# A change to a kernel

A Trainium2 kernel in raw Bass for eight cores. Each change is traced through the code before it is run; then its result is given, and at the end why.

## The inputs

From the reference program:

~~~python
D_MODEL = 1024
BATCH = 1
SEQ = 2048
DEPTH = 1
MIX_WIDTH = D_MODEL
CONV_WIDTH = MIX_WIDTH // 2
SSM_WIDTH = MIX_WIDTH - CONV_WIDTH
CONV_KERNEL = 31
SSM_GROUP = 16
SSM_GROUPS = SSM_WIDTH // SSM_GROUP
SSM_STATE = 64
IN_COLS = 2 * CONV_WIDTH + SSM_WIDTH
FFN_HIDDEN = ((8 * D_MODEL + 3 * 256 - 1) // (3 * 256)) * 256
DT_MIN = 1e-3
DT_MAX = 1e-1
NORM_EPS = 1e-6
kernel_name = "hybrid_conformer_s5_parallel_encoder"
_drawn_inputs = setup_inputs
def setup_inputs(seed: int = 0) -> dict:
    key = jax.random.key(seed)
    ks = jax.random.split(key, 24)
    f32 = jnp.float32
    L2 = (DEPTH, 2)
    def nrm(k, shape, scale):
        return jax.random.normal(k, shape, f32) * scale
    def gain(k, shape):
        return 1.0 + 0.05 * jax.random.normal(k, shape, f32)
    n_idx = jnp.arange(SSM_STATE, dtype=f32)
    a_im_base = jnp.broadcast_to(math.pi * n_idx, L2 + (SSM_GROUPS, SSM_STATE))
    return {
        "x": jax.random.normal(ks[0], (BATCH, SEQ, D_MODEL), f32),
        "mix_norm_pre": gain(ks[1], (DEPTH, D_MODEL)),
        "mix_norm_post": gain(ks[2], (DEPTH, D_MODEL)),
        "w_in": nrm(ks[3], (DEPTH, D_MODEL, IN_COLS), D_MODEL ** -0.5),
        "conv_dw_w": nrm(ks[4], (DEPTH, CONV_KERNEL, CONV_WIDTH), CONV_KERNEL ** -0.5),
        "conv_dw_b": nrm(ks[5], (DEPTH, CONV_WIDTH), 0.02),
        "conv_ln_g": gain(ks[6], (DEPTH, CONV_WIDTH)),
        "conv_ln_b": nrm(ks[7], (DEPTH, CONV_WIDTH), 0.02),
        "ssm_a_re": -0.5 + 0.01 * jax.random.normal(ks[8], L2 + (SSM_GROUPS, SSM_STATE), f32),
        "ssm_a_im": a_im_base + 0.01 * jax.random.normal(ks[9], L2 + (SSM_GROUPS, SSM_STATE), f32),
        "ssm_log_dt": jax.random.uniform(ks[10], L2 + (SSM_GROUPS,), f32, math.log(DT_MIN), math.log(DT_MAX)),
        "ssm_b_re": nrm(ks[11], L2 + (SSM_GROUPS, SSM_STATE, SSM_GROUP), (2 * SSM_GROUP) ** -0.5),
        "ssm_b_im": nrm(ks[12], L2 + (SSM_GROUPS, SSM_STATE, SSM_GROUP), (2 * SSM_GROUP) ** -0.5),
        "ssm_c_re": nrm(ks[13], L2 + (SSM_GROUPS, SSM_GROUP, SSM_STATE), (2 * SSM_STATE) ** -0.5),
        "ssm_c_im": nrm(ks[14], L2 + (SSM_GROUPS, SSM_GROUP, SSM_STATE), (2 * SSM_STATE) ** -0.5),
        "ssm_d": nrm(ks[15], (DEPTH, SSM_WIDTH), 1.0),
        "ssm_glu_w": nrm(ks[16], (DEPTH, SSM_WIDTH, SSM_WIDTH), SSM_WIDTH ** -0.5),
        "ssm_glu_b": nrm(ks[17], (DEPTH, SSM_WIDTH), 0.02),
        "w_out": nrm(ks[18], (DEPTH, MIX_WIDTH, D_MODEL), MIX_WIDTH ** -0.5),
        "ffn_norm_pre": gain(ks[19], (DEPTH, D_MODEL)),
        "ffn_norm_post": gain(ks[20], (DEPTH, D_MODEL)),
        "ffn_w_gate": nrm(ks[21], (DEPTH, D_MODEL, FFN_HIDDEN), D_MODEL ** -0.5),
        "ffn_w_up": nrm(ks[22], (DEPTH, D_MODEL, FFN_HIDDEN), D_MODEL ** -0.5),
        "ffn_w_down": nrm(ks[23], (DEPTH, FFN_HIDDEN, D_MODEL), FFN_HIDDEN ** -0.5),
    }
def setup_inputs(seed=0):
    import zlib
    import numpy as np
    out = dict(_drawn_inputs(seed))
    spreads = {}
    factors = {'conv_ln_b': 4.017,
     'ssm_a_re': 200.0,
     'ssm_glu_b': 8.0,
     'ssm_a_im': 34.608,
     'ssm_log_dt': 37.296,
     'ssm_b_re': 48.248,
     'ssm_b_im': 48.28,
     'ssm_c_re': 47.488,
     'ssm_c_im': 48.432}
    for name, (base, spread) in spreads.items():
        noise = np.random.default_rng([zlib.crc32(name.encode()), seed]).standard_normal(out[name].shape)
        drawn = base * np.exp(spread * noise) if base else spread * noise
        out[name] = __import__('jax').numpy.asarray(drawn.astype(out[name].dtype))
    for name, factor in factors.items():
        out[name] = (out[name] * factor).astype(out[name].dtype)
    return out
~~~

## The kernel

This version passes the check below. Parts that the changes do not touch are left out, as marked.

~~~python
import math
from contextlib import ExitStack
import concourse.bass as bass
from concourse import mybir
F32 = mybir.dt.float32
F32R = mybir.dt.float32r
I32 = mybir.dt.int32
ALU = mybir.AluOpType
ACT = mybir.ActivationFunctionType
P = 128
CORES = 8
EPS = 1e-6
# ... lines 13 to 15 left out
CH = 8
GQ = 8
# ... lines 18 to 21 left out
HALO = 16
UB = 512
# ... lines 24 to 35 left out
def hybrid_encoder(nc, t):
# ... lines 37 to 39 left out
    TOK, D = x_own.shape
    KD = D // P
    NT = TOK // P
    TAPS, CT = CONV_TAPS, D // 2 // P
    CW = CT * P
    G, H = GROUPS, GROUP
    NP_ = P // 2
    T = x_rows.shape[0]
    NC = T // CH
    OC = TOK // CH
    RC = NC - OC
    NSUP = RC // SUP
    NBLK = T // UB
    CIN = TOK + 2 * HALO
# ... lines 54 to 76 left out
    with ExitStack() as ctx:
        def sb(name, shape, dt=F32, scope=ctx):
            return scope.enter_context(nc.sbuf_tensor(name, shape, dt))
        def sem(name):
            return ctx.enter_context(nc.semaphore(name))
        def sems(name, n):
            return [sem(f"{name}{i}") for i in range(n)]
        def over(*layouts):
            made, sizes = [], []
            for layout in layouts:
                size = 0
                with ExitStack() as scope:
                    for name, shape, *dt in layout:
                        made.append(scope.enter_context(nc.sbuf_tensor(name, shape, *(dt or [F32]))))
                        size += -(-math.prod(shape[1:]) // 8) * 8
                sizes.append(size)
            sb("under_" + layouts[0][0][0], [P, max(sizes)])
            return made
        ident = sb("ident", [P, P])
        mean_w = sb("mean_w", [P, P])
# ... lines 97 to 119 left out
        epsc = sb("epsc", [P, 1])
# ... lines 121 to 137 left out
        u_own = sb("u_own", [P, G, OC])
# ... lines 139 to 143 left out
        br_t = cst[:, 0:3 * G].rearrange("p (g n) -> p g n", n=OC // RUN - 1)
        pt = sb("pt", [P, GQ, H, CH])
        sup = sb("sup", [P, 2, G, NSUP])
        b_in, own_rstd, m_in, sg = over(
            [("b_in", [P, 2, G, H])], [("own_rstd", [P, CIN])], [("m_in", [P, CH, P])],
            [("sg", [P, CT, TOK])])
        sw, gp_mix, gp_ffn = over([("sw", [P, 2, G, OC + 1])], [("gp_mix", [P, D]), ("gp_ffn", [P, D])])
        pv, pvi, pw, g12, t1, t2, chunk_pw, _, ci_t, cr_t, xb, z_ch = over(
# ... lines 152 to 154 left out
            [("xb", [P, NT, D]), ("z_ch", [P, CT, TOK])])
        g1, g2 = g12[:, 0:G * H], g12[:, G * H:2 * G * H]
        gg_even, bb, pe, s_sb, z_tok = over(
            [("gg_even", [P, 2, GQ, H, CH]), ("bb", [P, 2, G, H]), ("pe", [P, 2, G, CH])],
            [("s_sb", [P, 2, 2, GQ, PAIR])],
            [("z_tok", [P, G // GR, P])])
        gg = lambda q: (gg_even, gg_odd)[q % 2]
# ... lines 162 to 174 stand in the diff
        raw_landed = sems("raw_landed", RAW)
        raw_used = sems("raw_used", RAW)
        w_landed = sems("w_landed", XPB)
        c_landed = sems("c_landed", CT)
        shifted = sems("shifted", SLOTS)
        whi_done, split_done, used = sems("whi_done", RING), sems("split_done", RING), sems("used", RING)
        x_hi_done, x_lo_done, x_used = sems("x_hi_done", XR), sems("x_lo_done", XR), sems("x_used", XR)
        rows_landed = sems("rows_landed", 2)
        names = """table_loaded small_in w_first x_first consts_in ident_zero ident_ready pool_consts row_squares hid_up squares std_ready diag_made
# ... lines 184 to 192 stand in the diff
        s = {n: sem(n) for n in names.split()}
        u_landed = sems("u_landed", 2)
        def freed(n):
            kind, i = stream[n]
            step = 2 * i + 1
            if kind == "x":
                if step < KD:
                    return x_used[step % XR], step // XR + 1
                return x_lo_done[step % XR], (step - KD) // XR + 1
# ... lines 202 to 211 left out
        def done(i):
            if i < W_FFN:
                return s["conv_rows_done"], i - (W_FFN - RING) + 1
            return used[i % RING], (i - W_FFN) // RING + 1
        out_slot = lambda k: (W_FFN + k) % RING
        def weights_of_u_used(kk):
            step = STEPS - KD + 2 * kk + 1
# ... lines 219 to 224 left out
        def _(sp):
            def store_u(b):
                for m in range(CT):
                    sp.wait_ge(s["u_evac"], CT * b + m + 1)
                    sp.dma_start(u_d[b, m * GQ:(m + 1) * GQ].rearrange("g h j c -> (g h) (j c)"), u_st[:, m, :])\
                        .then_inc(s["u_stored"], 16)
            def load_u(unit):
                pair, q = divmod(unit, QUARTERS)
                sp.wait_ge(s["u_stored"], 16 * CT * 2 * (pair + 1))
                if unit >= 2:
                    sp.wait_ge(s["st_ready"], 4 * (unit - 1))
                for half in range(2):
                    sp.dma_start(u_sb[:, unit % 2, :, half * BC:(half + 1) * BC],
                                 u_d[2 * pair + half, q * GQ:(q + 1) * GQ].rearrange("g h j c -> (h j) g c"))\
                        .then_inc(u_landed[unit % 2], 16)
            def load_own_u():
                sp.dma_start(u_own[:], u_d[0, :, :, :, 0:OC].rearrange("g h j c -> (h j) g c"))\
                    .then_inc(s["u_own_in"], 16)
# ... lines 243 to 257 left out
            def load_toeplitz(q):
                sp.wait_ge(s["lag0_stored"], 16 * QUARTERS)
                if q:
                    sp.wait_ge(s["m_laid"], q)
                else:
                    sp.wait_ge(s["own_normed"], KD)
                for j in range(CH):
                    sp.dma_start(m_in[:, j], t_d[q, :, CH - 1 - j:2 * CH - 1 - j].rearrange("h j n -> h j n"))\
                        .then_inc(s["m_landed"], 16)
            def shift_columns(c):
                sp.wait_ge(s["c_done"], c + 1)
                if c >= SLOTS:
                    sp.wait_ge(s["conv_pe"], c - SLOTS + 1)
                for by in range(SH):
                    for q in range(SH):
                        sp.dma_start(cin_sh[by * LANES:(by + 1) * LANES, c % SLOTS, q, :],
                                     cin[q * LANES:(q + 1) * LANES, c, TAP0 + by:TAP0 + by + SPAN])\
                            .then_inc(shifted[c % SLOTS], 16)
            def load_residual():
                sp.wait_ge(s["scanned"], QUARTERS)
                for n in range(NT):
                    sp.dma_start(xb[:, n, :], x_own[n * P:(n + 1) * P, :]).then_inc(s["xb_landed"], 16)
                sp.wait_ge(s["xy_laid"], 2 * QUARTERS)
                for gain, n in ((gp_mix, "mix_norm_post"), (gp_ffn, "ffn_norm_post")):
                    sp.dma_start(gain[:], t[n][0].partition_broadcast(P)).then_inc(s["gp_in"], 16)
            load = lambda to, of: sp.dma_start(to, of).then_inc(s["consts_in"], 16)
            def load_w(kk):
                sp.dma_start(w_s[:, kk, :], w_units[W_U + kk]).then_inc(w_landed[kk], 16)
            def load_out_c(k):
                slot = out_slot(k)
                sp.wait_ge(*weights_of_u_used(slot))
                sp.dma_start(w_c[:, slot, :], w_units[W_OUT_C + k]).then_inc(c_landed[k], 16)
            def load_out_s(k):
                slot = out_slot(k)
                sp.wait_ge(s["conv_pe"], CT)
                sp.dma_start(w_s[:, slot, :], w_units[W_OUT_S + k]).then_inc(w_landed[slot], 16)
            beside = {("x", 0): (lambda: load_w(1),), ("x", 1): (lambda: load_w(2),),
                      ("x", 2): (lambda: load_w(3),),
                      ("x", 3): (lambda: load(b_in[:], t["s5_b"][:]), lambda: load(cc[:, 0:2], t["s5_c"][:]),
                                 lambda: load(dd[:].rearrange("p g h -> p (g h)"), t["s5_d"][:])),
                      ("x", 10): (lambda: store_u(0),), ("x", 13): (lambda: store_u(1), lambda: load_u(0), lambda: load_u(1)),
                      ("x", 15): (lambda: load_u(2), lambda: store_u(2)), ("w", 4): (lambda: load_u(3),),
# ... lines 300 to 311 stand in the diff
            for n, (kind, i) in enumerate(stream):
                units = x_units if kind == "x" else w_units
                if n >= RAW:
                    sp.wait_ge(*freed(n - RAW))
# ... lines 316 to 321 left out
            for n in range(2 * NT):
                cols = slice(n % 2 * 512, (n % 2 + 1) * 512)
                sp.wait_ge(s["rows_added"], 2 * NT + n + 1)
                sp.dma_start(out[n // 2 * P:(n // 2 + 1) * P, cols], xb[:, n // 2, cols]).then_inc(s["out_stored"], 16)
            sp.wait_ge(s["out_stored"], 32 * NT)
        def gg_product(engine, q, o, n, c):
            qg = slice(GQ * q, GQ * q + GQ)
            shape = [P, GQ, H, CH]
            return engine.tensor_tensor(o, pe[:, n, qg, :].unsqueeze(2).broadcast_to(shape),
                                        bb[:, c, qg, :].unsqueeze(3).broadcast_to(shape), ALU.mult)
        whole = slice(0, P)
        def step(engine, link_, cur, prev, level, gs, o, b1, b2, shape):
            pr = qr_t[:, level:level + 1, gs]
            pi = qi_t[:, level, :, gs]
            if len(shape) == 4:
                pr, pi = pr.unsqueeze(3), pi.unsqueeze(3)
            link_(engine.tensor_tensor(b1, prev, pr.broadcast_to(shape), ALU.mult), False)
            link_(engine.tensor_tensor(b2, prev[:, ::-1], pi.broadcast_to(shape), ALU.mult))
# ... lines 340 to 342 left out
        def fold_unit(engine, link_, unit, b1, b2, levels):
# ... lines 344 to 347 left out
            if levels[0] == LEVELS - 1:
                engine.wait_ge(s["st_evac"], st_evacs(2 * unit + 1, 1))
            for level in levels:
                half = n << level
                cur, prev = runs[:, :, :, SUP * n - half:], runs[:, :, :, SUP * n - 2 * half:SUP * n - half]
                of = lambda a: a.rearrange("p a g n -> p a (g n)")[:, :, 0:GQ * half]\
# ... lines 354 to 372 left out
        def low_part(engine, i):
            n = place["w", i]
            engine.wait_ge(whi_done[i % RING], splits(i))
            engine.tensor_tensor(w_lo[:, i % RING, :], raw[:, n % RAW, :], w_hi[:, i % RING, :].bitcast(F32),
                                 ALU.subtract).then_inc(split_done[i % RING], 1)
# ... lines 378 to 392 left out
        def _(pool):
            split_lo = lambda i: low_part(pool, i)
            pool.memset(ident[:], 0.0).then_inc(s["ident_zero"], 1)
# ... lines 396 to 398 left out
            pool.memset(mean_w[:], 1.0 / CW).then_inc(s["pool_consts"], 1)
            pool.memset(epsc[:], EPS).then_inc(s["pool_consts"], 1)
# ... lines 401 to 412 left out
            def chain(ins):
                chained[0] += 1
                ins.then_inc(s["pool_chain"], 1)
                pool.wait_ge(s["pool_chain"], chained[0])
# ... lines 417 to 470 left out
            def carry_powers():
# ... lines 472 to 481 left out
                fwd, bwd = slice(0, NP_), slice(NP_, P)
                for to, of in ((cr_t, ci_t[:, 0]), (ci_t[:, 0], ci_t[:, 1])):
                    for parts, slots, at in ((fwd, slice(0, NSUP), 0), (bwd, slice(4, NSUP), 0), (bwd, slice(0, 4), 3)):
                        n = slots.stop - slots.start
                        of_sup = mask[parts, slots].unsqueeze(1).broadcast_to([NP_, G, n])
                        product(to[parts, :, at:at + n], of[parts, :, slots], of_sup)
# ... lines 488 to 490 left out
            pool.wait_ge(s["step_powers"], 1)
# ... lines 492 to 494 left out
            pool.sem_inc(s["powers_made"], 1)
            start_powers()
            carry_powers()
            pool.sem_inc(s["powers_made"], 1)
            pool.wait_ge(s["lane_ready"], 1)
            pool.wait_ge(s["lag0_stored"], 16 * QUARTERS)
            pool.wait_ge(s["u_evac"], CT * NBLK)
            shape = [P, STRIDES * SH, LANES]
# ... lines 503 to 516 stand in the diff
                split_lo(i)
        @block.scalar
        def _(act):
            def scale_w(n):
                i, cols = n // 2, slice(n % 2 * UB, (n % 2 + 1) * UB)
                act.wait_ge(*((s["w_first"], 16) if n == 0 else (w_landed[i], 16)))
                act.activation(w_s[:, i, cols], w_s[:, i, cols], ACT.Copy, scale=g_mix[:, n:n + 1])\
                    .then_inc(s["scaled_done"], 1)
                act.wait_ge(s["scaled_done"], n + 1)
                act.activation(w_hi[:, i, cols], w_s[:, i, cols], ACT.Copy).then_inc(whi_done[i], 1)
            def split_hi(i):
# ... lines 528 to 530 left out
                act.activation(w_hi[:, i % RING, :], raw[:, n % RAW, :], ACT.Copy).then_inc(whi_done[i % RING], 1)
            def x_hi_step(n):
                at = place["x", n // 2]
                act.wait_ge(raw_landed[at % RAW], 16 * (at // RAW + 1))
                if n >= KD + XR:
                    act.wait_ge(x_used[n % XR], n // XR)
                act.activation(x_hi[:, n % XR, :], raw[:, at % RAW, n % 2 * UB:(n % 2 + 1) * UB], ACT.Copy)\
# ... lines 538 to 552 left out
            def copy_bc(i):
# ... lines 554 to 556 left out
                act.activation(rstd_bc[:], ps[:, 4, :], ACT.Copy).then_inc(s["bc_copied"], 1)
            def evacuate_u(b, tiles=range(CT)):
                if b:
                    act.wait_ge(s["u_stored"], 16 * CT * b)
                for m in tiles:
# ... lines 562 to 566 left out
                    act.activation(u_st[:, m, :], ps[:, m, :], ACT.Copy).then_inc(s["u_raw"], 1)
            def evacuate_e(q):
                for r in range(4):
                    act.wait_ge(s["et_ready"], 4 * q + r + 1)
                    g0 = GQ * q + 4 * (r % 2)
                    act.activation(ef[:, r // 2, g0:g0 + 4, :], ps[:, 6 + r % 2, :].rearrange("p (g n) -> p g n", g=4),
                                   ACT.Copy).then_inc(s["e_evac"], 1)
# ... lines 574 to 584 left out
            def evacuate_states(r):
# ... lines 586 to 589 left out
                if unit >= 2:
                    act.wait_ge(s["folded"], unit - 1)
# ... lines 592 to 594 left out
                for ri in range(2):
                    act.wait_ge(s["st_ready"], 2 * r + ri + 1)
# ... lines 597 to 600 left out
                    act.activation(to[0:NP_], far[0:NP_], ACT.Copy).then_inc(s["st_evac"], 1)
                    act.activation(to[NP_:P, :, ::-1, ::-1], far[NP_:P], ACT.Copy).then_inc(s["st_evac"], 1)
                    if first:
                        act.activation(sw[0:NP_, ri, g_own, 1:OC + 1], v[0:NP_, :, 0:OC], ACT.Copy)\
                            .then_inc(s["st_evac"], 1)
                        act.activation(sw[NP_:P, ri, g_own, OC:0:-1], v[NP_:P, :, 0:OC], ACT.Copy)\
                            .then_inc(s["st_evac"], 1)
# ... lines 608 to 614 left out
            def load_columns():
                act.wait_ge(s["squares"], 4 * NBLK)
# ... lines 617 to 619 left out
            def load_table(func, col):
                act.activation(std[:, col:col + 1], epsc[:, 0:1], func).then_inc(s["table_loaded"], 1)
# ... lines 622 to 650 left out
            def gate_conv(m):
                i = W_VG + 2 * m + 1
                act.wait_ge(*direct_done(i))
                if m >= 2:
                    act.wait_ge(s["c_done"], m - 1)
                act.activation(sig[:, m % 2, :], ps[:, 2 * (m % 2) + 1, 0:CIN], ACT.Sigmoid)\
                    .then_inc(s["sig_done"], 1)
            def lay_m(q):
                if q == 0:
                    act.wait_ge(s["conv_pe"], CT)
                act.wait_ge(s["m_landed"], 16 * CH * (q + 1))
                act.activation(m_sb[:, GQ * q:GQ * q + GQ, :].rearrange("p g (h j) -> p g h j", j=CH),
                               m_in[:].rearrange("p j (g h) -> p g h j", g=GQ), ACT.Copy).then_inc(s["m_laid"], 1)
            def evacuate_conv(c):
                act.wait_ge(s["conv_pe"], c + 1)
                act.activation(cv[:, c, :], ps[:, 4 + c % 2, 0:TOK], ACT.Identity,
                               bias=conv_b[:, c:c + 1]).then_inc(s["conv_done"], 1)
            def lay_xy(q):
                gs = slice(GQ * q, GQ * q + GQ)
                act.wait_ge(s["scanned"], q + 1)
                act.activation(x_y[0:NP_, :, gs, :], sw[0:NP_, :, gs, 0:OC], ACT.Copy).then_inc(s["xy_laid"], 1)
                act.activation(x_y[NP_:P, :, gs, :], sw[NP_:P, :, gs, OC - 1::-1], ACT.Copy).then_inc(s["xy_laid"], 1)
# ... lines 673 to 680 left out
            evacuate_conv(1)
            gate_conv(3)
            evacuate_states(12)
            evacuate_conv(2)
# ... lines 685 to 705 stand in the diff
            lay_xy(1)
            lay_m(3)
            load_table(ACT.Gelu_apprx_tanh, 11)
# ... lines 709 to 715 left out
            act.activation(z_by_j[:, 0:CH // 2], ps[:, 6, :].rearrange("p (j k c) -> p j k c", j=CH // 2, k=CT),
                           ACT.Copy).then_inc(s["z_placed"], 1)
            load_table(ACT.Sigmoid, 12)
            for k in range(CT):
                act.wait_ge(s["glu_ready"], 2 * (k // 2) + 2)
                act.activation(sg[:, k, :], ps[:, 4 + k // 2, (k % 2) * TOK:(k % 2 + 1) * TOK], ACT.Sigmoid,
                               bias=glu_b[:, k:k + 1]).then_inc(s["gate_done"], 1)
            load_table(ACT.Sqrt, 14)
            for i in (W_FFN, W_FFN + 1):
                split_hi(i)
            def rms_of_product(n, col, bank, before, ready, made):
                for a in range(2):
                    act.wait_ge(*made[a])
                    act.activation(sinks[n][:, a * 512:(a + 1) * 512], ps[:, bank + a, :], ACT.Square,
# ... lines 730 to 754 left out
            for m in range(FT):
# ... lines 756 to 759 left out
                act.activation(act_t[:, m % 2, :], ps[:, 2 * (m % 2), 0:TOK], ACT.Silu).then_inc(s["silu_h"], 1)
# ... lines 761 to 769 left out
        def _(v):
            made = [0]
            def link(ins, wait=True):
                made[0] += 1
                ins.then_inc(s["dve_chain"], 1)
                if wait:
                    v.wait_ge(s["dve_chain"], made[0])
# ... lines 777 to 797 left out
            def low_x(n):
                at = place["x", n // 2] % RAW
                v.wait_ge(x_hi_done[n % XR], (n - KD) // XR + 1)
                v.tensor_tensor(x_lo[:, n % XR, :], raw[:, at, n % 2 * UB:(n % 2 + 1) * UB],
                                x_hi[:, n % XR, :].bitcast(F32), ALU.subtract).then_inc(x_lo_done[n % XR], 1)
            def low_w(n):
                i, cols = n // 2, slice(n % 2 * UB, (n % 2 + 1) * UB)
                v.wait_ge(whi_done[i], n % 2 + 1)
                v.wait_ge(x_used[n % XR], n // XR + 1)
                v.tensor_tensor(w_lo[:, i, cols], w_s[:, i, cols], w_hi[:, i, cols].bitcast(F32),
                                ALU.subtract).then_inc(split_done[i], 1)
# ... lines 809 to 867 left out
            def discretise_3():
# ... lines 869 to 878 left out
                v.sem_inc(s["step_powers"], 1)
# ... lines 880 to 885 left out
            def add_d():
                v.wait_ge(s["cq_ready"], 6)
                v.wait_ge(s["lag0_ready"], 1)
                v.tensor_tensor(l0[:].rearrange("p q g h -> p (q g h)"), ps[0:H, 5, :],
                                dd[:].rearrange("p g h -> p (g h)"), ALU.add).then_inc(s["l_evac"], 1)
# ... lines 891 to 904 left out
            def output_matrices(q, ri):
# ... lines 906 to 908 left out
                else:
                    v.wait_ge(s["st_ready"], 4 * (QUARTERS + q - 2 + 1))
                for product in range(3 * ri, 3 * ri + 3):
                    f_part(v, link, q, product, pt[:])
                if ri:
                    v.sem_inc(s["f_ready"], 1)
# ... lines 915 to 922 left out
            def scale_u(i):
                v.wait_ge(s["bc_copied"], i + 1)
                for m in range(CT):
                    v.wait_ge(s["u_raw"], CT * i + m + 1)
                    v.tensor_tensor(u_st[:, m, :], u_st[:, m, :], rstd_bc[:], ALU.mult).then_inc(s["u_evac"], 1)
# ... lines 928 to 932 left out
            def left_rstd():
                v.wait_ge(s["bc_copied"], NBLK)
# ... lines 935 to 949 left out
            def fold_rest(unit):
                sum_unit(v, link, unit, t1[:], t2[:])
                v.sem_inc(s["folded"], 1)
            def scan_runs(steps):
                v.wait_ge(s["st_evac"], st_evacs(ROUNDS // 2 - 1, 1))
# ... lines 955 to 967 left out
            def scan_quarter(q):
# ... lines 969 to 979 left out
                link(v.tensor_tensor(b1, b1, b2, ALU.add))
                link(v.tensor_reduce(sw[:, :, gs, 0], b1, mybir.AxisListType.X, ALU.add))
                b1, b2 = scratch_of(2, GQ, OC // RUN - 1)
                shape = [P, 2, GQ, OC // RUN - 1]
                first = sw[:, :, gs, 0:1]
                to = sw[:, :, gs, RUN:OC:RUN]
                link(v.tensor_tensor(b1, first.broadcast_to(shape), br_t[:, gs].unsqueeze(1).broadcast_to(shape), ALU.mult),
                     False)
                link(v.tensor_tensor(b2, first[:, ::-1].broadcast_to(shape), bi_t[:, :, gs], ALU.mult))
                link(v.tensor_tensor(b1, b1, b2, ALU.add))
                link(v.tensor_tensor(to, to, b1, ALU.add))
                b1, b2 = scratch_of(2, GQ, OC // RUN, RUN - 1)
                shape = [P, GQ, OC // RUN, RUN - 1]
                runs = sw[:, :, gs, 0:OC].rearrange("p a g (i k) -> p a g i k", k=RUN)
                first, to = runs[:, :, :, :, 0:1], runs[:, :, :, :, 1:RUN]
                for ri in range(2):
                    link(v.tensor_tensor(b1[:, ri], first[:, ri].broadcast_to(shape),
                                         ar_t[:, gs, 1:RUN].unsqueeze(2).broadcast_to(shape), ALU.mult), False)
                for ri in range(2):
                    link(v.tensor_tensor(b2[:, ri], first[:, 1 - ri].broadcast_to(shape),
                                         ai_t[:, ri, gs, 1:RUN].unsqueeze(2).broadcast_to(shape), ALU.mult), ri == 1)
                flat = lambda b: b.rearrange("p a b c d -> p (a b c d)")
                link(v.tensor_tensor(flat(b1), flat(b1), flat(b2), ALU.add))
                for ri in range(2):
                    link(v.tensor_tensor(to[:, ri], to[:, ri], b1[:, ri], ALU.add), ri == 1)
                v.sem_inc(s["scanned"], 1)
            def gate_conv(m):
# ... lines 1007 to 1012 stand in the diff
            v.tensor_reduce(lane[:], ident[:].rearrange("p (b n) -> p n b", b=SH), mybir.AxisListType.X, ALU.add)\
                .then_inc(s["lane_ready"], 1)
            discretise_1()
# ... lines 1016 to 1050 left out
            v.wait_ge(s["powers_made"], 1)
# ... lines 1052 to 1062 left out
            fold_rest(0)
            fold(1)
            low_x(30)
            fold_rest(1)
# ... lines 1067 to 1072 left out
            fold_rest(2)
            fold(3)
            fold_rest(3)
            gate_conv(0)
            scan_runs(range(1, RUN // 2))
            gate_conv(1)
            scan_runs(range(RUN // 2, RUN))
# ... lines 1080 to 1087 stand in the diff
            fold(5)
# ... lines 1089 to 1098 stand in the diff
            fold(7)
            fold_rest(7)
            scan_quarter(3)
            v.wait_ge(s["zt_ready"], 2)
# ... lines 1103 to 1108 left out
            def residual(n, col, bank, gain, before, ready, last=False):
                halves = [slice(a * 512, (a + 1) * 512) for a in range(2)]
                def with_gain(a):
                    v.wait_ge(s["row_squares"], before + a + 1)
                    if a == 0:
                        v.tensor_scalar(part[:, col:col + 1], ssq[:, 2 * col:2 * col + 1], 1.0 / D, EPS, ALU.mult, ALU.add)\
# ... lines 1115 to 1121 left out
                link(v.reciprocal(rstd[:, col:col + 1], std[:, col:col + 1]))
                for a, cols in enumerate(halves):
# ... lines 1124 to 1126 left out
                    v.scalar_tensor_tensor(out=xb[:, n, cols], in0=tmp[:, n, cols], scalar=rstd[:, col:col + 1],
                                           in1=xb[:, n, cols], op0=ALU.mult, op1=ALU.add).then_inc(s["rows_added"], 1)
# ... lines 1129 to 1154 left out
        def _(pe_):
# ... lines 1156 to 1208 left out
            def project_u(n):
# ... lines 1210 to 1213 left out
                pe_.wait_ge(x_lo_done[n % XR], (n - KD) // XR + 1)
                for m in range(CT):
                    if kd == 0 and b:
                        pe_.wait_ge(s["u_raw"], CT * (b - 1) + m + 1)
                    cols = u_cols(kd, m)
# ... lines 1219 to 1241 left out
            def chunk_states(r):
# ... lines 1243 to 1246 left out
                for ri in range(2):
                    if r:
                        pe_.wait_ge(s["st_evac"], st_evacs(r - 1, ri))
# ... lines 1250 to 1252 left out
                    last.then_inc(s["st_ready"], 1)
# ... lines 1254 to 1275 left out
            def project_columns(i, bank, first):
                direct_ready(i)
                w = raw[:, place["w", i] % RAW, :].rearrange("p (k m) -> p k m", k=KD)
                for k in range(KD):
                    if first:
                        pe_.wait_ge(s["own_normed"], k + 1)
                    last = pe_.matmul(ps[:, bank, 0:CIN], w[:, k], cols[:, k, :], start=k == 0, stop=k == KD - 1)
                last.then_inc(direct_done(i)[0], 1)
            def value_gate(m, w):
                if m >= 2:
                    pe_.wait_ge(s["c_done"], m - 1)
                elif m == 1:
                    pe_.wait_ge(s["u_raw"], CT * NBLK)
                elif m == 0:
                    pe_.wait_ge(s["u_raw"], CT * (NBLK - 1) + 2)
                project_columns(W_VG + 2 * m + w, 2 * (m % 2) + w, m == 0 and w == 0)
            def convolve(c):
                if c == 0:
                    pe_.wait_ge(s["bc_copied"], NBLK)
                    pe_.wait_ge(s["l_evac"], 1)
                elif c >= 2:
                    pe_.wait_ge(s["conv_done"], c - 1)
                pe_.wait_ge(s["taps_laid"], c + 1)
                pe_.wait_ge(shifted[c % SLOTS], 16 * SH * SH * (c // SLOTS + 1))
                for j in range(STRIDES):
                    for q in range(SH):
                        last = pe_.matmul(ps[q * LANES:(q + 1) * LANES, 4 + c % 2, 0:TOK],
# ... lines 1303 to 1313 stand in the diff
            value_gate(1, 0)
            chunk_states(8)
            value_gate(1, 1)
            chunk_states(9)
# ... lines 1318 to 1322 left out
            value_gate(3, 0)
            convolve(1)
            value_gate(3, 1)
            chunk_states(12)
# ... lines 1327 to 1336 stand in the diff
                    toks = slice(n * P, (n + 1) * P)
                    halves = by_halves and n == NT - 1
                    steps = sorted(((a, j) for j in range(len(units)) for a in range(2)),
                                   key=lambda step: step if halves else step[::-1])
                    for a, j in steps:
# ... lines 1342 to 1346 left out
                        cols = slice(a * 512, (a + 1) * 512)
                        last = split_product(ps[:, base + 2 * n + a, :],
                                             (w_hi[:, i % RING, cols], w_lo[:, i % RING, cols]),
# ... lines 1350 to 1356 left out
            def conv_rows(k):
                pe_.wait_ge(c_landed[k], 16)
                pe_.wait_ge(s["silu_done"], k + 1)
                for n in range(NT):
                    for a in range(2):
                        last = pe_.matmul(ps[:, 2 * n + a, :], cv[:, k, n * P:(n + 1) * P], w_c[:, out_slot(k), a * 512:(a + 1) * 512],
                                          start=k == 0, stop=False)
                last.then_inc(s["conv_rows_done"], 1)
            def ssm_rows():
                for n in range(NT):
                    for k in range(CT):
# ... lines 1368 to 1373 left out
                        if n == NT - 1:
                            last.then_inc(s["ssm_rows_done"], 1)
                    if n == 0:
                        last.then_inc(s["mixed_ready"], 1)
            pe_.wait_ge(s["st_evac"], st_evacs(ROUNDS - 1, 1))
            pe_.wait_ge(s["u_own_in"], 16)
            def y_round(r):
                q = r // 2
                pe_.wait_ge(s["xy_laid"], 2 * (q + 1))
                pe_.wait_ge(s["f_ready"], q + 1)
                pe_.wait_ge(s["m_laid"], q + 1)
                place_, g0 = f_at[q]
                quad = lambda n: ps[OC * n:OC * (n + 1), 4 + r // 4, r % 4 * P:(r % 4 + 1) * P]
                for n in range(GR):
                    pe_.matmul(quad(n), u_own[:, GR * r + n, :], m_sb[:, GR * r + n, :], start=True, stop=False)
                for ri in range(2):
                    for n in range(GR):
                        g = GR * r + n
                        last = pe_.matmul(quad(n), x_y[:, ri, g, :], place_[:, ri, g0 + g % GQ, :], start=False,
# ... lines 1393 to 1395 left out
            def transpose_z():
                pe_.wait_ge(s["z_done"], 2)
                z = z_tok[:].rearrange("p r (h j) -> p j (r h)", j=CH)
                for j in range(CH):
# ... lines 1400 to 1405 stand in the diff
            for r in range(G // GR):
                y_round(r)
            transpose_z()
            for m in range(CT):
# ... lines 1410 to 1412 left out
                outs = slice((m % 2) * P, (m % 2 + 1) * P)
                for k in range(CT):
                    if m == 0 and k == 0:
                        pe_.wait_ge(s["z_placed"], 2)
                    last = pe_.matmul(ps[:, 4 + m // 2, (m % 2) * TOK:(m % 2 + 1) * TOK], w[:, k, outs], z_ch[:, k, :],
# ... lines 1418 to 1420 left out
            for n in range(NT):
                pe_.wait_ge(s["x1_ready"], n + 1)
                for bank in range(4):
                    for k in (bank, bank + 4):
                        at = k // 4 * TOK + n * P
# ... lines 1426 to 1432 left out
            for m in range(FT):
                if m >= 2:
                    pe_.wait_ge(s["hid_made"], m - 1)
                for w in range(2):
                    project(W_FFN + 2 * m + w, 2 * (m % 2) + w, TOK, (lambda k: pe_.wait_ge(s["lo2_done"], k + 1)) if m == 0 and w == 0 else None)
# ... lines 1438 to 1510 left out
~~~

## The check

Each version is built for the chip and then run in the instruction-level simulator with its race detector on. The run must end, and the outputs must be finite and agree with the reference within bounds. A version can fail by a data race, a semaphore race, a deadlock, NaN or inf, wrong values, a read of memory that it has not written, or a refusal by the build. The simulator fills memory that was never written with NaN and refuses most reads of bytes that still belong to an earlier tile.

## Change 1, to the kernel above

~~~diff
--- before.py
+++ after.py
@@ -162,13 +162,14 @@
         u_sb = sb("u_sb", [P, 2, GQ, PAIR])
         rows, x_cols, cin, cv, sig = over([("rows", [P, 2, D])], [("x_cols", [P, KD, CIN])],
                                           [("cin", [P, CT, CIN]), ("cv", [P, CT, TOK]), ("sig", [P, 2, CIN])])
-        x_hi, x_lo, power_tmp, bi_t, _, u_st, t_hi, t_lo, cols, x_y = over(
+        x_hi, x_lo, power_tmp, bi_t, _, u_st, t_hi, t_lo, cols, x_y, _, less_mean, minus_mean = over(
             [("x_hi", [P, XR, UB], F32R), ("x_lo", [P, XR, UB], F32R),
              ("power_tmp", [P, 2, P]), ("bi_t", [P, 2, G, OC // RUN - 1]), ("beside_t", [P, 64]), ("u_st", [P, CT, UB])],
             [("t_hi", [P, KD, TOK], F32R), ("t_lo", [P, KD, TOK], F32R)],
-            [("cols", [P, KD, CIN]), ("x_y", [P, 2, G, OC])])
+            [("cols", [P, KD, CIN]), ("x_y", [P, 2, G, OC]), ("where_bi_t", [P, 256]), ("less_mean", [P, P]),
+             ("minus_mean", [P, P])])
         sq = cin[:, :, 0:TOK]
-        ln_std, ln_mean, ln_rstd = sig[:, 0, 0:TOK], sig[:, 1, 0:TOK], sig[:, 1, 0:TOK]
+        ln_std, ln_rstd = sig[:, 0, 0:TOK], sig[:, 1, 0:TOK]
         z_by_j = z_ch[:].rearrange("p k (c j) -> p j k c", j=CH)
         ps = ctx.enter_context(nc.psum_tensor("ps", [P, 8, 512], F32))
         bank2 = lambda b: ps[:, b:b + 2, :].rearrange("p a n -> p (a n)")
@@ -184,9 +185,9 @@
             bc_ready bc_copied u_ready u_raw u_evac u_stored dve_chain act_chain angle_ready trig_ready scaled_done
             gg_made et_ready e_evac cq_zero cq_ready l_ready l_raw lt_ready lf_done lag0_ready l_evac t_stored t_placed lag0_stored
             m_landed m_laid columns_in own_rstd own_normed
-            u_own_in st_ready st_evac folded sig_done c_done lane_ready taps_laid conv_pe conv_done mean_ready mean_copied
-            dev_done conv_rows_done ssm_rows_done
-            sq_done var_ready lstd_ready lrstd_ready norm_done silu_done step_powers pool_chain powers_made scanned xy_laid f_ready
+            u_own_in st_ready st_evac folded sig_done c_done lane_ready taps_laid conv_pe conv_done less_mean_ready dev_made
+            conv_rows_done ssm_rows_done
+            sq_done var_ready lstd_ready norm_done silu_done step_powers pool_chain powers_made scanned xy_laid f_ready
             y_ready z_done zt_ready z_placed glu_ready gate_done s_done
             xb_landed gp_in mixed_ready mix_std x1_std tmp_made rows_added x1_ready part_ready
             tp2_ready hi2_done lo2_done silu_h hid_made hid_hi_done down_ready ffn_std out_stored"""
@@ -300,12 +301,12 @@
                       ("w", 6): (load_own_u, store_responses),
                       ("w", 7): (store_lag0, lambda: store_u(3), lambda: load_u(4), lambda: load_u(5)),
                       ("w", 10): (lambda: shift_columns(0),), ("w", 11): (lambda: shift_columns(1),),
-                      ("w", 12): (lambda: load_u(6), lambda: load_out_c(0)),
-                      ("w", 13): (lambda: shift_columns(2), lambda: load_out_c(1)),
-                      ("w", 22): (lambda: load_out_c(2), lambda: load_u(7)),
-                      ("w", 23): (lambda: shift_columns(3), lambda: load_toeplitz(0), lambda: load_out_c(3),
-                                  lambda: load_toeplitz(1), *(lambda k=k: load_out_s(k) for k in range(CT)),
-                                  lambda: load_toeplitz(2), lambda: load_toeplitz(3), load_residual)}
+                      ("w", 12): (lambda: load_u(6), lambda: shift_columns(2)),
+                      ("w", 13): (lambda: load_u(7), lambda: shift_columns(3), lambda: load_toeplitz(0),
+                                  *(lambda k=k: load_out_c(k) for k in range(CT))),
+                      ("w", 22): (lambda: load_toeplitz(1),),
+                      ("w", 23): (lambda: load_toeplitz(2), lambda: load_toeplitz(3),
+                                  *(lambda k=k: load_out_s(k) for k in range(CT)), load_residual)}
             sp.dma_start(w_s[:, 0, 0:UB], w_units[W_U][:, 0:UB]).then_inc(s["w_first"], 16)
             sp.dma_start(raw[:, 0, 0:UB], x_units[0][:, 0:UB]).then_inc(s["x_first"], 16)
             sp.dma_start(w_s[:, 0, UB:D], w_units[W_U][:, UB:D]).then_inc(w_landed[0], 16)
@@ -503,14 +504,10 @@
             for c in range(CT):
                 pool.tensor_tensor(taps[:, c], conv_w[:, c].unsqueeze(2).broadcast_to(shape),
                                    lane[:].unsqueeze(1).broadcast_to(shape), ALU.mult).then_inc(s["taps_laid"], 1)
-            pool.wait_ge(s["mean_copied"], 1)
-            for k in range(CT):
-                pool.tensor_tensor(cv[:, k, :], cv[:, k, :], ln_mean, ALU.subtract).then_inc(s["dev_done"], 1)
-            pool.wait_ge(s["lrstd_ready"], 1)
-            pool.wait_ge(s["dev_done"], CT)
-            for k in range(CT):
-                pool.wait_ge(s["sq_done"], k + 1)
-                pool.tensor_tensor(cv[:, k, :], cv[:, k, :], ln_rstd, ALU.mult).then_inc(s["norm_done"], 1)
+            pool.wait_ge(s["u_stored"], 16 * CT * NBLK)
+            pool.tensor_scalar(minus_mean[:], mean_w[:], -1.0, None, ALU.mult).then_inc(s["less_mean_ready"], 1)
+            pool.wait_ge(s["less_mean_ready"], 1)
+            pool.tensor_tensor(less_mean[:], ident[:], minus_mean[:], ALU.add).then_inc(s["less_mean_ready"], 1)
             pool.wait_ge(s["ssm_rows_done"], CT)
             pool.wait_ge(s["x1_ready"], NT)
             for i in range(W_FFN, NW):
@@ -685,21 +682,19 @@
             evacuate_states(13)
             evacuate_conv(3)
             load_table(ACT.Sqrt, 9)
-            act.wait_ge(s["mean_ready"], 1)
-            act.activation(ln_mean, ps[:, 0, 0:TOK], ACT.Copy).then_inc(s["mean_copied"], 1)
+            lay_m(0)
             for k in range(CT):
-                act.wait_ge(s["dev_done"], k + 1)
-                act.activation(sq[:, k, :], cv[:, k, :], ACT.Square).then_inc(s["sq_done"], 1)
+                act.wait_ge(s["dev_made"], k + 1)
+                act.activation(sq[:, k, :], ps[:, k, 0:TOK], ACT.Square).then_inc(s["sq_done"], 1)
             act.wait_ge(s["var_ready"], 1)
-            act.activation(ln_std, ps[:, 0, TOK:2 * TOK], ACT.Sqrt, bias=epsc[:, 0:1]).then_inc(s["lstd_ready"], 1)
+            act.activation(ln_std, ps[:, 4, 0:TOK], ACT.Sqrt, bias=epsc[:, 0:1]).then_inc(s["lstd_ready"], 1)
             evacuate_states(14)
-            lay_m(0)
+            lay_m(1)
             evacuate_states(15)
             lay_xy(0)
-            lay_m(1)
             load_table(ACT.Silu, 10)
             for k in range(CT):
-                act.wait_ge(s["norm_done"], k + 1)
+                act.wait_ge(s["norm_done"], k // 2 + 1)
                 act.activation(cv[:, k, :], cv[:, k, :], ACT.Silu, scale=ln_g[:, k:k + 1], bias=ln_b[:, k:k + 1])\
                     .then_inc(s["silu_done"], 1)
             lay_m(2)
@@ -1007,6 +1002,12 @@
                 v.wait_ge(s["sig_done"], m + 1)
                 v.tensor_tensor(cin[:, m, :], ps[:, 2 * (m % 2), 0:CIN], sig[:, m % 2, :], ALU.mult)\
                     .then_inc(s["c_done"], 1)
+            def normalise_conv():
+                v.wait_ge(s["lstd_ready"], 1)
+                link(v.reciprocal(ln_rstd, ln_std))
+                for k in (0, 2):
+                    v.tensor_tensor(cv[:, k:k + 2, :], ps[:, k:k + 2, 0:TOK],
+                                    ln_rstd.unsqueeze(1).broadcast_to([P, 2, TOK]), ALU.mult).then_inc(s["norm_done"], 1)
             v.wait_ge(s["pool_consts"], 3)
             v.wait_ge(s["ident_ready"], 1)
             v.wait_ge(s["small_in"], 16)
@@ -1080,8 +1081,8 @@
             gate_conv(2)
             local_starts()
             fold(4)
+            fold_rest(4)
             gate_conv(3)
-            fold_rest(4)
             v.wait_ge(s["powers_made"], 2)
             scan_quarter(0)
             output_matrices(2, 0)
@@ -1089,10 +1090,9 @@
             fold_rest(5)
             scan_quarter(1)
             output_matrices(2, 1)
+            normalise_conv()
             fold(6)
             fold_rest(6)
-            v.wait_ge(s["lstd_ready"], 1)
-            v.reciprocal(ln_rstd, ln_std).then_inc(s["lrstd_ready"], 1)
             output_matrices(3, 0)
             output_matrices(3, 1)
             scan_quarter(2)
@@ -1303,11 +1303,20 @@
                                           taps[:, c, j * SH + q, :], cin_sh[:, c % SLOTS, q, SH * j:SH * j + TOK],
                                           start=j == 0, stop=j == STRIDES - 1)
                 last.then_inc(s["conv_pe"], 1)
-            def moments(of, cols, done_, made):
+            def centre():
+                pe_.wait_ge(s["c_done"], CT)
+                pe_.wait_ge(s["less_mean_ready"], 2)
+                pe_.wait_ge(s["conv_done"], CT)
                 for k in range(CT):
-                    pe_.wait_ge(done_, k + 1)
-                    last = pe_.matmul(ps[:, 0, cols], mean_w[:], of(k), start=k == 0, stop=k == CT - 1)
-                last.then_inc(made, 1)
+                    for n in range(CT):
+                        last = pe_.matmul(ps[:, k, 0:TOK], less_mean[:] if n == k else minus_mean[:], cv[:, n, :],
+                                          start=n == 0, stop=n == CT - 1)
+                    last.then_inc(s["dev_made"], 1)
+            def variance():
+                for k in range(CT):
+                    pe_.wait_ge(s["sq_done"], k + 1)
+                    last = pe_.matmul(ps[:, 4, 0:TOK], mean_w[:], sq[:, k, :], start=k == 0, stop=k == CT - 1)
+                last.then_inc(s["var_ready"], 1)
             chunk_states(7)
             for w in range(2):
                 value_gate(0, w)
@@ -1327,10 +1336,9 @@
             convolve(2)
             chunk_states(13)
             convolve(3)
-            pe_.wait_ge(s["c_done"], CT)
-            moments(lambda k: cv[:, k, :], slice(0, TOK), s["conv_done"], s["mean_ready"])
+            centre()
             chunk_states(14)
-            moments(lambda k: sq[:, k, :], slice(TOK, 2 * TOK), s["sq_done"], s["var_ready"])
+            variance()
             chunk_states(15)
             def rows_product(units, first, total, base, act_of, ready, tile_made, by_halves=False):
                 for n in range(NT):
@@ -1400,6 +1408,7 @@
                     last = pe_.transpose(ps[:, 6 + j // 4, j % 4 * P:(j % 4 + 1) * P], z[:, j], ident[:])
                     if j % 4 == 3:
                         last.then_inc(s["zt_ready"], 1)
+            pe_.wait_ge(s["norm_done"], 2)
             for k in range(CT):
                 conv_rows(k)
             pe_.wait_ge(s["conv_done"], CT)
~~~

### Trace

1. Hunks in order.
   - The `over` group of `x_hi` gains `where_bi_t`, `less_mean` and `minus_mean` in its third layout, and `ln_mean` goes.
   - The semaphore names change: `less_mean_ready` and `dev_made` come; `mean_ready`, `mean_copied`, `dev_done` and `lrstd_ready` go.
   - The SP `beside` table moves `shift_columns`, `load_u(7)`, `load_out_c`, `load_toeplitz` and `load_out_s`.
   - Pool drops the subtraction and scaling of `cv`, and builds `minus_mean` and `less_mean`.
   - ACT squares from PSUM banks 0–3, takes the root from bank 4, and moves `lay_m(0)` and `lay_m(1)`.
   - DVE gains `normalise_conv`, and `fold_rest(4)` goes before `gate_conv(3)`.
   - PE replaces `moments` with `centre` and `variance`, and waits for `norm_done` 2 before `conv_rows`.

2. Overlay. TOK = 256, CIN = 288, KD = 8, G = 32, OC = 32. In the third layout `cols` takes floats 0–2304, `x_y` 2304–4352, `where_bi_t` 4352–4608, `less_mean` 4608–4736 and `minus_mean` 4736–4864. `br_t` takes `3 * G`, so `OC // RUN - 1` is 3 and in the first layout `bi_t` is 192 floats; with `beside_t` that is 256, the size of `where_bi_t`. The value of XR is left out; XR = 4 puts `bi_t` at 4352 and `u_st` at 4608. The new matrices then lie on `u_st[:, 0, 0:256]`. `t_hi` and `t_lo` end at 4096 and do not reach them. The first layout ends at 6656, so nothing grows.

3. Is `u_st` dead when Pool writes there? `pool.wait_ge(s["u_stored"], 16 * CT * NBLK)` is 256. Sixteen stores add 16 each, so 256 means that every store has read its bytes. The ACT and DVE writes to `u_st` precede those stores through `u_evac`. The last, `store_u(3)`, is at ("w", 7) and needs nothing from this part of Pool, so the wait is met.

4. Who wrote `mean_w` and `ident` before Pool reads them? Pool did, and consecutive Pool instructions are no barrier by the Trainium skill's GPSIMD page. Here `lane_ready` stands between: DVE signals it after `pool_consts` 3 and `ident_ready`, and Pool waits for it. Then `minus_mean` = -1/512 raises `less_mean_ready` to 1, Pool waits for 1, and `less_mean` raises it to 2. PE waits for 2. Both are SBUF-only float32 operations.

5. Arithmetic of `centre`. Bank k receives the sum over n of W_n.T @ cv_n, with `less_mean` at n == k and `minus_mean` otherwise: cv_k minus the mean over 512 channels. Both matrices are symmetric, so the transposed stationary operand changes nothing. Variance is `mean_w` times the squares, as before, with `bias=epsc`. DVE multiplies the centred PSUM values by the reciprocal root, and the Silu applies gain and bias. The values match the old sequence.

6. PSUM banks. Banks 0–3 belonged to `value_gate`; `centre` waits for `c_done` 4, so the last DVE gate has read, and the sigmoid before it through `sig_done`. `conv_done` 4 frees banks 4 and 5, and bank 4 takes the variance. ACT squares bank k after `dev_made` k+1 while PE writes bank k+1, which is no shared bank. DVE reads banks 0–3 after `lstd_ready`, which follows `var_ready`, which follows all four `sq_done`. Could `conv_rows` overwrite banks 2–3 under the second DVE read? `silu_done` 1 alone would allow it, but `pe_.wait_ge(s["norm_done"], 2)` closes it. The ACT read of bank 4 lies behind the same chain before `y_round` starts there.

7. `cv`, `sq` and `sig`. DVE overwrites `cv` only after `lstd_ready`, when the `centre` matmuls are complete. Silu k waits for k // 2 + 1, that is 1, 1, 2, 2, against two increments. `sq` overlays `cin`, whose last reader is the shift DMA; `conv_done` 4 implies `conv_pe` 4 and all shifts landed. `ln_std` goes onto `sig[:, 0]` and `ln_rstd` onto `sig[:, 1]`, both dead after `c_done` 4. `link` orders the reciprocal before its two readers.

8. SP order, for deadlock. At w12 `load_u(6)` needs `st_ready` 20, then `shift_columns(2)` needs `c_done` 3. At w13 `load_u(7)` needs 24, that is `chunk_states(11)`, before `shift_columns(3)`. PE reaches rounds up to 11 before `value_gate(3, 0)` if the left-out lines 1318–1322 hold them; round 12 is printed after it. Of the shifts, `convolve(1)` needs only the one at w11. `chunk_states(14)` finds unit 7 requested at w13. The start of W_VG is left out: `shift_columns(2)` at w12 needs the gate units of m = 2 already loaded. The keys w4, w6 and w7 lie in the stream, while the U and output weights have their own loads, which suggests gate units from w4 or earlier; then w9 is the last needed.

9. `lay_m(0)` now stands before the squares. It needs `conv_pe` 4 and `m_landed` 128. `load_toeplitz(0)` at w13 needs `lag0_stored`, `own_normed` and the shifts before it, none waiting for the squares. `load_toeplitz(1)` waits for `m_laid` 1; `lay_m(1)` follows `evacuate_states(14)`. Toeplitz 2 waits for `m_laid` 2 and toeplitz 3 for 3, given by `lay_m(2)` after the Silus. Those need only `norm_done`. `load_out_c` is already issued, and `load_out_s` is needed only by `ssm_rows`. The chain has no cycle.

10. DVE cycle test. `normalise_conv` stands after `fold_rest(5)` and before `fold(6)`. The variance needs rounds up to 14 on PE; round 14 needs the evacuation of round 13, unit 6, which needs `folded` 5. `fold_rest(4)` supplies that before `gate_conv(3)`. `evacuate_states(14)` needs `folded` 6, from `fold_rest(5)`, also before the block. `fold(6)` and `fold(7)` then find their evacuations. Moving `fold_rest(4)` forward adds no wait on `gate_conv(3)`.

11. Weighing. No printed line leaves an access uncovered. The riskiest new access is `conv_rows` writing banks that DVE still reads, closed by the `norm_done` 2 wait; next is `less_mean` over `u_st`, closed by `u_stored` 256. Residual risk lies in the left-out stream order and XR. The forecast is a pass.

Verdict before the run: it passes the check (chance of passing: 81 in 100).

### Result

The version passed the check. It also gave the right result on a Trainium2 chip.

## Why change 1 passed

A near version failed with a data race:

~~~text
PsumBankConflict: PSUM bank conflict (core 0): PE WRITE(ps) and the earlier DVE READ(ps) both use PSUM bank 2, partitions 0-31, and nothing orders them: the earlier instruction is DVE instruction #374 and engine PE is only synchronized with DVE instructions through #373.
Prior Instruction I-2397 : DVE TensorTensor out=[dt.float32@cv_set+512:[[1024, 128], [1, 512]]] in=[dt.float32@ps_set+1024:[[4096, 128], [512, 2], [1, 256]], dt.float32@sig_set+288:[[576, 128], [0, 2], [1, 256]]] op=AluOpType.mult  update:S[norm_done]++1
[cut]
~~~

From that version to this one:

~~~diff
--- before.py
+++ after.py
@@ -1409,4 +1409,5 @@
                     if j % 4 == 3:
                         last.then_inc(s["zt_ready"], 1)
+            pe_.wait_ge(s["norm_done"], 2)
             for k in range(CT):
                 conv_rows(k)
~~~

The place most easily broken is the reuse of PSUM banks 0–3. After this change DVE reads the centred values straight from PSUM: `normalise_conv` multiplies `ps[:, k:k + 2, 0:TOK]` for k = 0 and 2. `conv_rows(0)` then writes `ps[:, 2 * n + a, :]`, banks 0 to 3, with `start=k == 0`.

Its own waits are `c_landed`, for its weights, and `silu_done` 1, which reaches back only to the first DVE product: the first Silu waits for `norm_done` `k // 2 + 1` = 1. The second product, on banks 2 and 3, is ordered before the PE writes only by `pe_.wait_ge(s["norm_done"], 2)`.

The near version lacked just that line. Its message names a PE write to bank 2 against DVE instruction #374, which reads `ps_set+1024` over two banks, and says that PE was synchronized only through #373. That matches `norm_done` reaching PE as 1 rather than 2.

The rule comes from the message and the Trainium skill's PSUM page: two engines on one bank and quadrant must be ordered. In the kernel before the change the waits `c_done`, `conv_done` and `sq_done` stood in the same chain, and the normalising product read `cv` in SBUF on Pool, so no DVE read of banks 2 and 3 was pending there.

The trace in hindsight. The forecast was right. Step 6 decided it: it asked whether `conv_rows` could overtake the second DVE read, saw that `silu_done` 1 does not prevent it, and closed it with the `norm_done` 2 wait.

The recounts hold: 16 stores give 256, the third layout ends at 4864, and the Silu thresholds are 1, 1, 2, 2. 

Steps 2 and 8 rested on left-out lines: XR, the start of W_VG and the place of `chunk_states(11)`. The simulator pass settles for this program that no deadlock arises and that no race was reported at `u_st`; the exact overlay offsets stay unprinted.

To carry over. When an elementwise operand moves from SBUF to PSUM and is read in several instructions, check that the next matmul into those banks waits for the last of the reads, not only for a consumer of the first.
